# A change to a kernel

A Trainium2 kernel in raw Bass. Each change is traced through the code before it is run; then its result is given, and at the end why.

## The inputs

From the reference program:

~~~python
D_MODEL = 1024
BATCH = 1
SEQ = 512
DEPTH = 2
DEC_BATCH = 8
DEC_SEQ = 1
PAST_LEN = 4096
PAGE_SIZE = 128
N_EVEN = (DEPTH + 1) // 2
N_ODD = DEPTH // 2
D_POOL = D_MODEL // 2
POOL_WINDOWS = (2, 4, 8, 16)
N_POOL_GROUPS = len(POOL_WINDOWS)
POOL_GROUP_DIM = D_POOL // N_POOL_GROUPS
POOL_HIST = max(POOL_WINDOWS) - 1
D_CONV = D_MODEL // 2
CONV_WIDTH = 3
CONV_HIST = CONV_WIDTH - 1
D_IN_EVEN = D_POOL + 3 * D_CONV
D_SGU = D_MODEL
CHUNK = 128
N_SGU_HEADS = 8
SGU_HEAD_DIM = D_SGU // N_SGU_HEADS
N_GROUPS = 4
EXPERTS_PER_GROUP = 4
N_EXPERTS = N_GROUPS * EXPERTS_PER_GROUP
TOP_K = 2
D_EXPERT = 512
EPS = 1e-6
kernel_name = "hybrid_pool_conv_sgu_hmoe_step"
_drawn_inputs = setup_inputs
def setup_inputs(seed: int = 0) -> dict:
    key = jax.random.key(seed)
    ks = jax.random.split(key, 24)
    f32 = jnp.float32
    def nrm(k, shape, scale):
        return jax.random.normal(k, shape, f32) * scale
    return {
        "x_prompt": nrm(ks[0], (BATCH, SEQ, D_MODEL), 1.0),
        "x_sample": nrm(ks[1], (DEC_BATCH, DEC_SEQ, D_MODEL), 1.0),
        "state_pool": nrm(ks[2], (N_EVEN, DEC_BATCH, POOL_HIST, D_POOL), 1.0),
        "state_conv": nrm(ks[3], (N_EVEN, DEC_BATCH, CONV_HIST, D_CONV), 1.0),
        "norm_mix": 1.0 + nrm(ks[4], (DEPTH, D_MODEL), 0.05),
        "w_in_even": nrm(ks[5], (N_EVEN, D_MODEL, D_IN_EVEN), D_MODEL ** -0.5),
        "w_pool": nrm(ks[6], (N_EVEN, N_POOL_GROUPS, POOL_GROUP_DIM, POOL_GROUP_DIM), POOL_GROUP_DIM ** -0.5),
        "pool_scale": 1.0 + nrm(ks[7], (N_EVEN, D_POOL), 0.1),
        "conv_w": nrm(ks[8], (N_EVEN, CONV_WIDTH, D_CONV), CONV_WIDTH ** -0.5),
        "w_out_even": nrm(ks[9], (N_EVEN, D_POOL + D_CONV, D_MODEL), (D_POOL + D_CONV) ** -0.5),
        "w_in_odd": nrm(ks[10], (N_ODD, D_MODEL, 2 * D_SGU), D_MODEL ** -0.5),
        "sgu_norm": 1.0 + nrm(ks[11], (N_ODD, D_SGU), 0.05),
        "w_sgu": nrm(ks[12], (N_ODD, N_SGU_HEADS, CHUNK, CHUNK), CHUNK ** -0.5),
        "b_sgu": 1.0 + nrm(ks[13], (N_ODD, N_SGU_HEADS, CHUNK), 0.1),
        "w_out_odd": nrm(ks[14], (N_ODD, D_SGU, D_MODEL), D_SGU ** -0.5),
        "norm_ffn": 1.0 + nrm(ks[15], (DEPTH, D_MODEL), 0.05),
        "w_router_group": nrm(ks[16], (DEPTH, D_MODEL, N_GROUPS), D_MODEL ** -0.5),
        "b_router_group": nrm(ks[17], (DEPTH, N_GROUPS), 0.01),
        "w_router_expert": nrm(ks[18], (DEPTH, D_MODEL, N_EXPERTS), D_MODEL ** -0.5),
        "b_router_expert": nrm(ks[19], (DEPTH, N_EXPERTS), 0.01),
        "w_gate": nrm(ks[20], (DEPTH, N_EXPERTS, D_MODEL, D_EXPERT), D_MODEL ** -0.5),
        "w_up": nrm(ks[21], (DEPTH, N_EXPERTS, D_MODEL, D_EXPERT), D_MODEL ** -0.5),
        "w_down": nrm(ks[22], (DEPTH, N_EXPERTS, D_EXPERT, D_MODEL), D_EXPERT ** -0.5),
        "norm_final": 1.0 + nrm(ks[23], (D_MODEL,), 0.05),
    }
def setup_inputs(seed=0):
    import zlib
    import numpy as np
    out = dict(_drawn_inputs(seed))
    spreads = {}
    factors = {'b_router_group': 6.733, 'b_router_expert': 4.366}
    for name, (base, spread) in spreads.items():
        noise = np.random.default_rng([zlib.crc32(name.encode()), seed]).standard_normal(out[name].shape)
        drawn = base * np.exp(spread * noise) if base else spread * noise
        out[name] = __import__('jax').numpy.asarray(drawn.astype(out[name].dtype))
    for name, factor in factors.items():
        out[name] = (out[name] * factor).astype(out[name].dtype)
    return out
~~~

## The kernel

This version passes the check below. Parts that the changes do not touch are left out, as marked.

~~~python
from contextlib import ExitStack
from functools import partial
import concourse.bass as bass
from concourse import mybir
F32 = mybir.dt.float32
F32R = mybir.dt.float32r
BF16 = mybir.dt.bfloat16
I32 = mybir.dt.int32
U32 = mybir.dt.uint32
ALU = mybir.AluOpType
ACT = mybir.ActivationFunctionType
AX_X = mybir.AxisListType.X
P = 128
D = 1024
# ... lines 15 to 18 left out
NT = 5
ROWS = [P, P, P, P, NS]
KC = D // P
NG, EPG = 4, 4
NE = NG * EPG
DE = 512
FC = DE // P
# ... lines 26 to 30 left out
GATE, UP, DOWN = range(3)
MAX_OVER = 8
MAX_BLOCKS = NE + MAX_OVER
TABLE = MAX_BLOCKS + 2
BIG = -3.0e38
def need(eng, sem, count):
    if isinstance(count, int) and count <= 0:
        return
    eng.wait_ge(sem, count)
# ... lines 40 to 48 left out
def trunk(nc, x_prompt, x_sample, state_pool, state_conv, norm_mix, w_in_even, w_pool, pool_scale,
# ... lines 50 to 52 left out
    with ExitStack() as ctx:
# ... lines 54 to 67 left out
        wbuf = [[full for full, _ in pair] for pair in wpair]
        wbuf_r = [[rounded for _, rounded in pair] for pair in wpair]
# ... lines 70 to 73 left out
        ident = sb("ident", [P, P])
# ... lines 75 to 96 left out
        rs = sb("rs", [P, 5, NT])
# ... lines 98 to 116 left out
        c16 = sb("c16", [P, 5, NE])
        zero16 = sb("zero16", [P, NE])
        over = prod[:, :, :, :].rearrange("p k t e -> p (k t) e")[:, 0:MAX_OVER, :]
        over2 = sb("over2", [P, MAX_OVER, NE])
# ... lines 121 to 125 left out
        eidx = sb("eidx", [P, NE])
# ... lines 127 to 131 left out
        table = sb("table", [P, 2 * TABLE + 1], I32)
# ... lines 133 to 142 left out
        rT = arena_a[:, 0:KC * T].rearrange("p (c t) -> p c t", c=KC)
        xg = [arena_a[:, k * D:(k + 1) * D] for k in range(2)]
        xT_flat = [arena_a_r[:, k:k + D] for k in (2048, 3072)]
        xT_parts = [v.rearrange("p (c s) -> p c s", c=KC) for v in xT_flat]
        act_g = arena_a[:, 4096:4608]
# ... lines 148 to 153 stand in the diff
        hT_lo = arena_b_r[:, :].rearrange("p (c t) -> p c t", c=KC)
        hT_hi = wbuf_r[0][1][:, :].rearrange("p (c t) -> p c t", c=KC)
        pT_r = arena_a_r[:, :].rearrange("p (m t) -> p m t", m=16)
        pT_hi = [[pT_r[:, 12 + c if c < 4 else 4 + c, :] for c in range(KC)],
                 [hT_lo[:, c, :] for c in range(KC)]]
        b_bc = arena_a[:, 8 * T + 2048:8 * T + 3072].rearrange("p (h t) -> p h t", h=NH)
        xs = arena_c[:, :].rearrange("p (j d) -> p j d", j=NT)
# ... lines 161 to 169 left out
        ps = ctx.enter_context(nc.psum_tensor("ps", [P, 8, 512], F32))
# ... lines 171 to 178 left out
        ld_w = [[[sem(f"ld_w{l}{k}{p}") for p in range(2)] for k in range(3)] for l in range(2)]
# ... lines 180 to 194 left out
        wo_done, x_upd = sem("wo_done"), sem("x_upd")
# ... lines 196 to 202 left out
        moe = []
        for l in range(2):
            moe.append({k: sem(f"m{l}_{k}") for k in (
                "onehot", "id_mm", "ids_f", "ids", "xT_mm", "xT_hi", "xT_lo", "h1_mm", "silu", "h3_mm", "hid", "hT_mm", "hT_hi", "hT_lo",
                "gate_hi", "gate_lo", "up_hi", "up_lo", "down_hi", "down_lo",
                "y_mm", "y_out")})
            moe[l]["turn"] = sem(f"m{l}_turn")
            moe[l]["ld_x"] = [sem(f"m{l}_ld_x{p}") for p in range(2)]
            moe[l]["st_y"] = [sem(f"m{l}_st_y{p}") for p in range(2)]
        ld_y = [sem(f"ld_y{j}") for j in range(NT)]
        y_add, results_in = sem("y_add"), sem("results_in")
# ... lines 214 to 216 left out
        quarter_buf = [wbuf[0][0], wbuf[1][0], wbuf[0][0], wbuf[1][0]]
        quarter_lo = [wbuf_r[0][0], wbuf_r[1][0], wbuf_r[0][0], wbuf_r[1][0]]
        chunk_hi = wbuf_r[1][1][:, :].rearrange("p (m c n) -> p m c n", m=4, c=KC)
        half_buf = [wbuf[2][0], wbuf[2][1]]
        half_lo = [wbuf_r[2][0], wbuf_r[2][1]]
        half_hi = [wbuf_r[0][0], wbuf_r[1][1]]
        OUT_ORDER = [[0, 4, 1, 5, 2, 6, 3, 7], list(range(KC))]
# ... lines 224 to 228 left out
        def tok(j):
            return slice(j * P, j * P + ROWS[j])
        def in_cols(w, q):
            return w[0].rearrange("(c p) n -> p c n", p=P)[:, :, q * 512:(q + 1) * 512]
        def as_kn(buf, k):
            return buf[:, 0:4096].rearrange("p (c n) -> p c n", c=k)
        def chunk_of(buf, m):
            return as_kn(buf, KC)[:, :, m * P:(m + 1) * P]
        def piece_of(buf, p):
# ... lines 238 to 246 stand in the diff
        def run_blocks(eng, l, body):
            eng.wait_ge(table_ok, l + 1)
            pairs = load_pairs(eng)
            for b in range(3):
                body(b, b % 2, b, False)
            with eng.Fori(2, pairs) as i:
                body(2 * i - 1, 1, i, False)
                body(2 * i, 0, i, False)
            body(2 * pairs - 1, 1, pairs, True)
            return pairs
        def before_same(b, par, i):
            return b // 2 if isinstance(b, int) else (i - 1 if par == 1 else i)
        def half_up(b, i):
            return (b + 1) // 2 if isinstance(b, int) else i
        def ring_slot(kind, par, g):
# ... lines 262 to 267 stand in the diff
        def small_loads(sp):
            sp.dma_start(raw_hist, state_pool[0].rearrange("b t c -> (b t) c")).then_inc(ld_hist, 16)
            sp.dma_start(raw_chist, state_conv[0].rearrange("b t c -> (b t) c")).then_inc(ld_hist, 16)
            sp.dma_start(raw_ws, w_sgu[0].rearrange("h t s -> t h s")).then_inc(ld_ws, 16)
            sp.dma_start(wpool_sb[:, :, :], w_pool[0].rearrange("g c d -> c g d")).then_inc(ld_small, 16)
            for l in range(2):
                sp.dma_start(wr[:, l, :, 0:NG], w_rg[l].rearrange("(c p) e -> p c e", p=P)).then_inc(ld_small, 16)
                sp.dma_start(wr[:, l, :, NG:], w_re[l].rearrange("(c p) e -> p c e", p=P)).then_inc(ld_small, 16)
            sp.dma_start(br[:, :, 0:NG], b_rg.partition_broadcast(P)).then_inc(ld_small, 16)
            sp.dma_start(br[:, :, NG:], b_re.partition_broadcast(P)).then_inc(ld_small, 16)
            sp.dma_start(w00[:, :], w_sgu[0, :, 0, 0:1].rearrange("h a -> (h a)").partition_broadcast(NS),
                          allow_slow_non_contiguous=True).then_inc(ld_small, 16)
        @block.sync
        def _(sp):
            xp = x_prompt[0].rearrange("(j p) d -> j p d", p=P)
            for j in range(NT):
                src = xp[j] if j < 4 else x_sample.rearrange("b s d -> (b s) d")
                sp.dma_start(x[0:ROWS[j], j, :], src).then_inc(ld_x[j], 16)
            def projections(l, w_in, w_out):
# ... lines 287 to 298 stand in the diff
                for h in range(2):
                    if l == 1:
                        sp.wait_ge(moe[0]["y_mm"], 4 * pairs - 2 + 2 * h)
                    sp.dma_start(as_kn(half_buf[h], KC),
                                 w_out[0].rearrange("(c p) n -> p c n", p=P)[:, :, h * 512:(h + 1) * 512]
                                 ).then_inc(ld_out[h], 16)
                for n in range(2, 4):
# ... lines 306 to 339 stand in the diff
            projections(1, w_in_odd, w_out_odd)
            experts_of(1)
            yp = y_prompt[0].rearrange("(j p) d -> j p d", p=P)
            for j in range(NT):
                if j < BY_POOL:
                    sp.wait_ge(fin_pool, j + 1)
                else:
                    sp.wait_ge(fin_done, j - BY_POOL + 1)
                dst = yp[j] if j < 4 else y_sample.rearrange("b s d -> (b s) d")
                sp.dma_start(dst, x[0:ROWS[j], j, :]).then_inc(fin_st, 16)
            sp.wait_ge(fin_st, 16 * NT)
            sp.wait_ge(out_st, 16 * 6)
            sp.wait_ge(state_st, 32)
        @block.gpsimd
        def _(pool):
            step = Chain(pool, const_step)
            step(pool.memset(ident[:, :], 0.0))
            step(pool.affine_select(out=ident[:, :], in_=ident[:, :], compare_op=ALU.not_equal, fill=1.0,
# ... lines 358 to 370 left out
            pool.iota(eidx[:, :], [[1, NE]], base=0, channel_multiplier=0, **flt)
# ... lines 372 to 397 left out
            for l in range(2):
                m = moe[l]
# ... lines 400 to 411 left out
                def gather_rows(b, par):
                    pool.wait_ge(m["ids"], b + 1)
                    if not isinstance(b, int):
                        pool.sem_inc(m["turn"], 1)
                    pool.indirect_dma_start(
                        out=xg[par], out_offset=None, in_=xrows[:, :],
                        in_offset=bass.IndirectOffsetOnAxis(ap=ids[:, par:par + 1], axis=0)
# ... lines 419 to 424 left out
                def body(b, par, i, last):
# ... lines 426 to 428 left out
                    if isinstance(b, int) and b == 0:
                        return
                    pool.wait_ge(m["y_out"], b)
# ... lines 432 to 438 stand in the diff
                pool.wait_ge(m["st_y"][1], 16 * pairs)
                pool.wait_ge(m["ld_x"][0], 16 * pairs + 16)
# ... lines 441 to 443 left out
                for j in range(NT):
                    for k in range(2):
# ... lines 446 to 448 left out
                        pool.indirect_dma_start(
                            out=yg[q % 8][0:ROWS[j], :], out_offset=None, in_=yrows[:, :],
                            in_offset=bass.IndirectOffsetOnAxis(ap=slots[0:ROWS[j], k, j:j + 1],
# ... lines 452 to 457 left out
                if l == 0:
                    for j in range(NT):
                        pool.wait_ge(tile_hi, NT + j + 1)
                        pool.tensor_tensor(hT_lo[:, :, tok(j)], hT[:, :, tok(j)], hT_hi[:, :, tok(j)].bitcast(F32),
                                           ALU.subtract).then_inc(tile_lo, 1)
        @block.tensor
        def _(pe):
            def transpose_tile(ph, j, src, first_bank):
                for c in range(KC):
                    last = pe.transpose(ps[:, first_bank + c // 4, (c % 4) * P:(c % 4) * P + ROWS[j]],
                                        src[0:ROWS[j], c * P:(c + 1) * P], ident[0:ROWS[j], 0:ROWS[j]])
                return last
            def normed_tile(ph, j):
                n = NT * ph + j
                if ph % 2:
                    pe.wait_ge(x_upd, NT * (ph // 2) + j + 1)
# ... lines 474 to 479 left out
                transpose_tile(ph, j, (xs, x)[ph % 2][:, j, :], 4 + 2 * (j % 2)).then_inc(tr_done, 1)
            def split_product(out, stationary, moving, chunks=range(KC), before=None, opens=True, closes=True):
                terms = [(k, a, b) for k in chunks for a, b in ((0, 0), (0, 1), (1, 0))]
                for i, (k, a, b) in enumerate(terms):
                    if before and i % 3 == 0:
                        before(i // 3)
                    last = pe.matmul(out, stationary[a](k), moving[b](k), start=(opens and i == 0),
                                     stop=(closes and i == len(terms) - 1))
                return last
# ... lines 489 to 513 left out
            def project_out(l, ready):
                for j in range(NT):
                    ready(j)
                    pair = 2 * (j % 2)
                    need(pe, x_upd, NT * l + j - 1 if j >= 2 else 0)
                    for h in range(2):
                        last = split_product(ps[0:ROWS[j], pair + h, :],
                                             (lambda k: pT_hi[l][k][:, tok(j)], lambda k: pT_r[:, k, tok(j)]),
                                             (lambda k: as_kn(half_hi[h], KC)[:, k, :],
                                              lambda k: as_kn(half_lo[h], KC)[:, k, :]),
                                             OUT_ORDER[l], partial(chunk_ready, l, h) if j == 0 else None)
                    last.then_inc(wo_done, 1)
# ... lines 526 to 532 left out
            def router(l, j):
# ... lines 534 to 536 left out
                need(pe, lg_done, NT * l + j)
                for k in range(KC):
                    last = pe.matmul(ps[0:ROWS[j], (4, 6)[j % 2], 0:NG + NE], rT[:, k, tok(j)],
                                     wr[:, l, k, :], start=(k == 0), stop=(k == KC - 1))
                last.then_inc(lg_mm, 1)
            def ranks(l):
                pe.wait_ge(rank_in, l + 1)
                for j in range(NT):
                    for i in range(j + 1):
                        pe.matmul(ps[:, 4, j * NE:(j + 1) * NE], ones_b[:, :] if i < j else before_b[:, :],
                                  pairs_b[:, i, :], start=(i == 0), stop=(i == j), skip_group_check=True)
                for i in range(NT):
                    last = pe.matmul(ps[:, 5, 0:NE], ones_b[:, :], pairs_b[:, i, :], start=(i == 0), stop=(i == NT - 1))
                last.then_inc(rank_mm, 1)
            def experts_blocks(l):
                m = moe[l]
                def rows_T(b, par):
# ... lines 554 to 567 stand in the diff
                                      range(4 * g, 4 * g + 4), opens=(g == 0), closes=(g == 1)).then_inc(done, 1)
                def gate(b, par):
                    first_product(GATE, b, par, m["h1_mm"])
                def up(b, par):
                    first_product(UP, b, par, m["h3_mm"])
                def hidden_T(b):
# ... lines 574 to 597 stand in the diff
                    for j in range(NT):
                        last = pe.matmul(ps[:, 7, 4 * par:4 * par + 2], onehot[:, par, j, :], tok_id[:, j, :],
# ... lines 600 to 605 left out
                def body(b, par, i, last):
                    nonlocal before_x
                    first = isinstance(b, int) and b == 0
                    pe.wait_ge(m["xT_lo"], b + 1)
                    need(pe, m["silu"], b)
                    gate(b, par)
                    if not first:
                        hidden_T(b - 1)
                    if not last:
                        numbers(b + 2, par)
                    need(pe, m["hid"], b)
                    up(b, par)
                    if not last:
# ... lines 619 to 628 stand in the diff
                nv = NV if c < 4 else 5
                last = pe.transpose(ps[:, 0, c * NV:c * NV + nv], raw_vec[0:nv, c * P:(c + 1) * P],
                                    ident[0:nv, 0:nv])
            last.then_inc(vec_t, 1)
            def extra0(n):
                if n == 2:
# ... lines 635 to 637 left out
                    for g in range(4):
                        pe.transpose(ps[:, 4, g * NS * PH:(g + 1) * NS * PH], raw_hist[:, g * P:(g + 1) * P],
                                     ident[0:NS * PH, 0:NS * PH])
                    for g in range(4):
                        last = pe.transpose(ps[:, 5, g * NS * CH:(g + 1) * NS * CH],
                                            raw_chist[:, g * P:(g + 1) * P], ident[0:NS * CH, 0:NS * CH])
                    last.then_inc(vec_t, 1)
                if n == 6:
                    pe.wait_ge(ld_ws, 16)
                    for h in range(NH):
                        last = pe.transpose(ps[:, 6 + h // 4, (h % 4) * P:(h % 4 + 1) * P],
                                            raw_ws[:, h, :], ident[:, :])
                    last.then_inc(vec_t, 1)
                if n == 20:
                    pe.wait_ge(z_done, 4)
                    for g in range(4):
                        last = pe.transpose(ps[0:CH + NS, 4, g * P:(g + 1) * P],
                                            pT[:, 12 + g, SEQ - CH:T], ident[:, :])
                    last.then_inc(ost_t, 1)
                if n in POOL_AFTER:
# ... lines 658 to 664 left out
                    need(pe, ya_done, g - 1)
# ... lines 666 to 713 left out
        def _(act):
# ... lines 715 to 719 left out
            def root(ph, j, src):
                n = NT * ph + j
                r = slice(0, ROWS[j])
                act.activation(junk[r, :], src, ACT.Square, accum_out=ss[r, ph, j:j + 1]).then_inc(sq_done, 1)
# ... lines 724 to 735 left out
            def hi_tile(l, j):
                ph = 2 * l
                act.wait_ge(ev_d, NT * ph + j + 1)
                act.wait_ge(ev_a, NT * ph + j + 1)
                act.copy(hT_hi[:, :, tok(j)], hT[:, :, tok(j)]).then_inc(tile_hi, 1)
            def hi_chunk(l, c):
                q, m = c // 4, c % 4
                act.wait_ge(ld_in[q], 16 * (l + 1))
                act.copy(chunk_hi[:, m, :, :], chunk_of(quarter_buf[q], m)).then_inc(w_hi, 1)
            def hi_piece(l, h, p):
                act.wait_ge(ld_out[h], 16 * (l + 1))
                act.copy(piece_of(half_hi[h], p), piece_of(half_buf[h], p)).then_inc(wo_hi[h], 1)
# ... lines 748 to 754 left out
            def convolved_hi(g):
                act.wait_ge(yb_done, g + 1)
                act.copy(pT_hi[0][4 + g], pT[:, 4 + g, :]).then_inc(p_hi, 1)
            def take_projection(l, func):
                for n, (q, m, part) in enumerate(PRODUCTS):
# ... lines 760 to 770 left out
                    if l == 0 and n == 22:
                        act.wait_ge(ost_t, 1)
                        act.copy(ost_z, ps[0:CH + NS, 4, :]).then_inc(ost_e, 1)
                    if l == 0 and n == 26:
                        act.wait_ge(ost_t, 2)
                        act.copy(ost_u, ps[0:PH + NS, 5, :]).then_inc(ost_e, 1)
# ... lines 777 to 786 left out
            def v_square(j):
                r = slice(0, ROWS[j])
                act.wait_ge(v_cp, j + 1)
                need(act, v_sq, j)
                act.activation(junk[r, :], xs[r, j, :], ACT.Square, accum_out=ss[r, 4, j:j + 1]).then_inc(v_sq, 1)
            def exponentials(l):
                act.wait_ge(ex_in, l + 1)
                act.activation(ex[:, :, :], ex[:, :, :], ACT.Exp).then_inc(ex_out, 1)
            def experts_blocks(l):
                m = moe[l]
# ... lines 797 to 828 stand in the diff
                    hi_up(0, 0, 1, g)
                def body(b, par, i, last):
                    first = isinstance(b, int) and b == 0
# ... lines 832 to 834 left out
                    act.wait_ge(m["h1_mm"], 2 * b + 2)
                    need(act, m["hid"], b)
                    act.activation(act_g, ps[:, 0, :], ACT.Silu).then_inc(m["silu"], 1)
                    if not first:
                        hidden_hi(b - 1)
                        hi_down(b - 1, 1 - par, n, 1)
                    if not last:
                        hi_gate(b + 1, 1 - par, n + 1, 0)
# ... lines 843 to 857 stand in the diff
            act.wait_ge(consts, 1)
            fetch_root_table()
# ... lines 860 to 868 left out
            for l in range(2):
# ... lines 870 to 877 left out
                else:
                    for n, (c0, c1, j) in enumerate(MIXED):
                        act.wait_ge(mix_done, n + 1)
                        act.copy(hT_lo[:, c0:c1, tok(j)], pT[:, c0:c1, tok(j)]).then_inc(p_hi, 1)
                    act.wait_ge(vn_done, NT)
                    act.dma_start(v_p[0, 0], xs[:, 3, :]).then_inc(out_st, 16)
                    act.dma_start(v_s[0].rearrange("b s d -> (b s) d"), xs[0:NS, 4, :]).then_inc(out_st, 16)
                ph = 2 * l + 1
                fetch_root_table()
                for j in range(NT):
                    act.wait_ge(x_upd, NT * l + j + 1)
                    root(ph, j, x[0:ROWS[j], j, :])
# ... lines 890 to 896 stand in the diff
                    for c in range(4):
                        hi_chunk(1, c)
# ... lines 899 to 907 left out
            for j in range(NT):
                r = slice(0, ROWS[j])
# ... lines 910 to 914 left out
                if 1 <= j <= BY_POOL:
                    act.wait_ge(fin_rs, j)
                    act.activation(x[:, j - 1, :], x[:, j - 1, :], ACT.Copy, scale=rs[:, 4, j - 1:j]
                                   ).then_inc(fin_scaled, 1)
        @block.vector
        def _(dve):
            step = Chain(dve, dve_step)
            def scale_rows(ph, j):
                n = NT * ph + j
                r = slice(0, ROWS[j])
                dve.wait_ge(rt_done, n + 1)
                dve.reciprocal(rs[r, ph, j:j + 1], rt[r, ph, j:j + 1]).then_inc(rc_done, 1)
                dve.wait_ge(rc_done, n + 1)
                if ph % 2 == 0:
                    dve.tensor_scalar(xs[r, j, :], x[r, j, :], rs[r, ph, j:j + 1], None, ALU.mult
# ... lines 930 to 938 stand in the diff
                return vecT[:, 0:4, row:row + 1].to_broadcast([P, 4, n])
            def evacuate(ph, j, dst):
                n = NT * ph + j
                row = (0, 2, 1, 3)[ph]
                dve.wait_ge(tr_done, n + 1)
                src = ps[:, 4 + 2 * (j % 2), :].rearrange("p (c t) -> p c t", c=4)[:, :, 0:ROWS[j]]
                dve.tensor_tensor(dst[:, 0:4, tok(j)], src, gain(row, ROWS[j]), ALU.mult).then_inc(ev_d, 1)
            def bc(ap, shape):
                return ap.to_broadcast(shape)
            def first_best(src, top, onehot):
                s = [P, 5 * NT, 4]
                step(dve.tensor_reduce(top, src, AX_X, ALU.max))
                step(dve.tensor_tensor(eq[:, :, :], src, bc(top.unsqueeze(2), s), ALU.is_equal))
# ... lines 952 to 954 left out
            def one_hot(l, b, par, e=None):
                m = moe[l]
                need(dve, m["id_mm"], b - 1)
# ... lines 958 to 960 left out
                else:
                    first = table_f[:, bass.ds(TABLE + b, 1)]
                dve.scalar_tensor_tensor(out=onehot[:, par, :, :], in0=bc(rank1[:, :, bass.ds(e, 1)], s),
                                         scalar=first, in1=bc(count1[:, :].unsqueeze(1), s),
                                         op0=ALU.subtract, op1=ALU.is_equal).then_inc(m["onehot"], 1)
            def token_numbers(l, b, par):
                m = moe[l]
                dve.wait_ge(m["id_mm"], b + 1)
                need(dve, m["xT_mm"], b - 1)
# ... lines 970 to 972 left out
                dve.tensor_copy(ids[:, par:par + 1], ids_f[:, par:par + 1]).then_inc(m["ids"], 1)
            def rows_T(l, b):
# ... lines 975 to 980 stand in the diff
                first_best(lg[:, :, :].rearrange("p t (a j) -> p (t a) j", j=4), best[:, 0, :], flat[0])
                step.aside(dve.tensor_tensor(goh[:, :, :], oh[:, 0, :, 0, :],
# ... lines 983 to 1000 left out
                cnt = ps[:, 5, 0:NE]
                rank = ps[:, 4, 0:NT * NE].rearrange("p (t e) -> p t e", t=NT)
                sE = [P, NT, NE]
                s2 = [P, 2, NT, NE]
                step(dve.scalar_tensor_tensor(out=rank1[:, :, :], in0=rank, scalar=1.0, in1=pairs_b[:, :, :],
                                              op0=ALU.add, op1=ALU.mult))
                th = over[:, 0:4, :].rearrange("p a e -> p (a e)").rearrange("p (e a) -> p e a", e=NE)
                step(dve.tensor_tensor(th, bc(cnt.unsqueeze(2), [P, NE, 4]),
                                       bc(thr[:, :].unsqueeze(1), [P, NE, 4]), ALU.is_gt))
                one_hot(l, 0, 0)
                one_hot(l, 1, 1)
# ... lines 1012 to 1017 stand in the diff
                sO = [P, MAX_OVER, NE]
                jb = bc(jidx[:, :].unsqueeze(2), sO)
# ... lines 1020 to 1023 left out
                step(dve.tensor_reduce(table_f[:, NE:NE + MAX_OVER], over2[:, :, :], AX_X, ALU.add))
# ... lines 1025 to 1030 left out
                step(dve.tensor_scalar(table_f[:, TABLE + NE:TABLE + MAX_BLOCKS], o8[:, 3, :], float(P), None,
                                       ALU.mult))
                step(dve.tensor_tensor(o8[:, 0, 0:4], bc(ocs[:, NE - 1:NE], [P, 4]), thr2[:, :], ALU.is_gt))
                step(dve.tensor_reduce(table_f[:, 2 * TABLE:], o8[:, 0, 0:4], AX_X, ALU.add))
# ... lines 1035 to 1040 stand in the diff
                yr = rows[:, :, :]
                step(dve.tensor_scalar(yr, rank1[:, :, :], float(P), None, ALU.is_le))
                step(dve.tensor_tensor(yr, yr, bc(dlt.unsqueeze(1), sE), ALU.mult))
# ... lines 1044 to 1055 left out
                step(dve.tensor_scalar(both, e2, 1.0, None, ALU.add))
                step(dve.reciprocal(share, both))
                step(dve.tensor_tensor(gates[:, 0, :], top, share, ALU.mult))
# ... lines 1059 to 1078 stand in the diff
                        one_hot(l, b + 3, 1 - par, e)
                    dve.wait_ge(m["silu"], b + 1)
                    dve.wait_ge(m["h3_mm"], 2 * b + 2)
# ... lines 1082 to 1100 stand in the diff
                for k in range(2):
                    n = 2 * NT * l + 2 * j + k
# ... lines 1103 to 1107 left out
            def add_projection(l, j):
                r = slice(0, ROWS[j])
                dve.wait_ge(wo_done, NT * l + j + 1)
                dve.tensor_tensor(x[r, j, :], x[r, j, :], bank2(2 * (j % 2))[r, :], ALU.add).then_inc(x_upd, 1)
            def logits(l, j):
                r = slice(0, ROWS[j])
                dve.wait_ge(lg_mm, NT * l + j + 1)
                dve.scalar_tensor_tensor(out=lg[r, j, :], in0=ps[r, (4, 6)[j % 2], 0:NG + NE],
                                         scalar=rs[r, 2 * l + 1, j:j + 1], in1=br[r, l, :],
                                         op0=ALU.mult, op1=ALU.add).then_inc(lg_done, 1)
            def after_projection(l):
                ph = 2 * l + 1
                for j in range(NT):
                    add_projection(l, j)
                    if j >= 1:
                        evacuate(ph, j - 1, rT)
                    if j >= 2:
                        logits(l, j - 2)
                    if j == NT - 1:
                        evacuate(ph, j, rT)
                    scale_rows(ph, j)
# ... lines 1129 to 1132 left out
            def low(value_r, value, hi, done):
                dve.tensor_tensor(value_r, value, hi.bitcast(F32), ALU.subtract).then_inc(done, 1)
            def lo_tile(l, j):
                dve.wait_ge(tile_hi, NT * l + j + 1)
                low(hT_lo[:, :, tok(j)], hT[:, :, tok(j)], hT_hi[:, :, tok(j)], tile_lo)
# ... lines 1138 to 1248 left out
            for j in range(NT):
# ... lines 1250 to 1252 left out
                dve.tensor_copy(xs[r, j, :], bank2(4 + 2 * (j % 2))[r, :]).then_inc(v_cp, 1)
# ... lines 1254 to 1294 left out
            def finish(j):
                r = slice(0, ROWS[j])
                dve.wait_ge(v_rt, 1 + j + 1)
                if j < BY_POOL:
                    dve.reciprocal(rs[r, 4, j:j + 1], rt[r, 4, j:j + 1]).then_inc(fin_rs, 1)
# ... lines 1300 to 1330 left out
~~~

## The check

Each version is built for the chip and then run in the instruction-level simulator with its race detector on. The run must end, and the outputs must be finite and agree with the reference within bounds. A version can fail by a data race, a semaphore race, a deadlock, NaN or inf, wrong values, a read of memory that it has not written, or a refusal by the build. The simulator fills memory that was never written with NaN and refuses most reads of bytes that still belong to an earlier tile.

## Change 1, to the kernel above

~~~diff
--- before.py
+++ after.py
@@ -148,6 +148,8 @@
         hid = arena_a[:, 4608:5120]
         hidT_flat = [arena_a_r[:, k:k + DE] for k in (5120, 5632)]
         hidT_parts = [v.rearrange("p (c s) -> p c s", c=FC) for v in hidT_flat]
+        hidT_last_flat = [v[:, 0:DE] for v in xT_flat]
+        hidT_last = [v.rearrange("p (c s) -> p c s", c=FC) for v in hidT_last_flat]
         yg = [arena_a[:, k * D:(k + 1) * D] for k in range(8)]
         hT = arena_b[:, :].rearrange("p (c t) -> p c t", c=KC)
         yo = [arena_b[:, k * D:(k + 1) * D] for k in range(2)]
@@ -238,9 +240,7 @@
             return as_kn(buf, KC)[:, 2 * p:2 * p + 2, :]
         def after_products(c):
             return 2 * c - 4
-        def expert_view(w, l):
-            return w[l].rearrange("e (c p) n -> e p c n", p=P)
-        experts = [[expert_view(w, l) for w in (w_gate, w_up, w_down)] for l in range(2)]
+        experts = [[w[l].rearrange("e (p c) n -> e p c n", p=P) for w in (w_gate, w_up, w_down)] for l in range(2)]
         def load_pairs(eng):
             return NE // 2 + eng.value_load(table[0:1, 2 * TABLE:2 * TABLE + 1], min_val=0,
                                             max_val=MAX_OVER // 2)
@@ -262,6 +262,8 @@
             return ring[(g if par == 1 else 2 + g) if kind == GATE else
                         (2 + g if par == 1 else g) if kind == UP else
                         (g if par == 1 else 2 + g)]
+        ebuf = [wbuf[GATE][::-1], wbuf[UP], wbuf[DOWN]]
+        ebuf_r = [wbuf_r[GATE][::-1], wbuf_r[UP], wbuf_r[DOWN]]
         def group_of(buf, g):
             return buf[:, g * GROUP:(g + 1) * GROUP]
         block = ctx.enter_context(nc.Block())
@@ -287,12 +289,15 @@
                 def quarter(n):
                     sp.dma_start(as_kn(quarter_buf[n], KC), in_cols(w_in, QUARTERS[l][n])
                                  ).then_inc(ld_in[n], 16)
-                for n in range(2):
-                    if l == 1:
-                        sp.wait_ge(moe[0][("h1_mm", "h3_mm")[n]], 4 * pairs - 2)
-                    quarter(n)
-                    if l == 0 and n == 0:
-                        small_loads(sp)
+                if l == 0:
+                    quarter(0)
+                    small_loads(sp)
+                    quarter(1)
+                else:
+                    sp.wait_ge(moe[0]["h1_mm"], 4 * pairs)
+                    quarter(0)
+                    sp.wait_ge(moe[0]["h3_mm"], 4 * pairs - 2)
+                    quarter(1)
                 if l == 1:
                     for j in range(NT):
                         sp.wait_ge(ld_y[j], 32)
@@ -306,34 +311,47 @@
                     sp.wait_ge(mm_done, 32 * l + 8 * (n - 1))
                     quarter(n)
             def load_weights(l, k, par, src):
-                sp.dma_start(as_kn(wbuf[k][par], KC if k < 2 else FC), src).then_inc(ld_w[l][k][par], 16)
+                sp.dma_start(as_kn(ebuf[k][par], KC if k < 2 else FC), src).then_inc(ld_w[l][k][par], 16)
             def experts_of(l):
                 m = moe[l]
                 sp.wait_ge(mm_done, 32 * (l + 1))
-                load_weights(l, 1, 0, experts[l][1][0])
-                load_weights(l, 0, 1, experts[l][0][1])
+                load_weights(l, GATE, 0, experts[l][GATE][0])
+                load_weights(l, UP, 0, experts[l][UP][0])
                 def store_tokens(j):
                     sp.wait_ge(xs_done, NT * (2 * l + 1) + j + 1)
                     sp.dma_start(xrows[j * P:j * P + ROWS[j], :], xs[0:ROWS[j], j, :]).then_inc(xs_st, 16)
                 for j in range(NT - 1):
                     store_tokens(j)
                 sp.wait_ge(wo_done, NT * (l + 1))
-                load_weights(l, 0, 0, experts[l][0][0])
+                load_weights(l, GATE, 1, experts[l][GATE][1])
                 store_tokens(NT - 1)
-                load_weights(l, 2, 0, experts[l][2][0])
+                load_weights(l, DOWN, 0, experts[l][DOWN][0])
                 sp.wait_ge(m["ld_x"][1], 16)
-                load_weights(l, 1, 1, experts[l][1][1])
-                load_weights(l, 2, 1, experts[l][2][1])
+                load_weights(l, UP, 1, experts[l][UP][1])
+                load_weights(l, DOWN, 1, experts[l][DOWN][1])
                 sp.wait_ge(table_ok, l + 1)
                 pairs = load_pairs(sp)
-                with sp.Fori(1, pairs) as i:
-                    for par in range(2):
-                        b = 2 * i + par
-                        e = sp.value_load(table[0:1, bass.ds(b, 1)], min_val=0, max_val=NE - 1)
-                        for k, used in enumerate(("h1_mm", "h3_mm", "y_mm")):
-                            sp.wait_ge(m[used], 2 * b - 2)
-                            load_weights(l, k, par, experts[l][k][bass.ds(e, 1)].rearrange(
-                                "a p c n -> (a p) c n"))
+                def expert_of(b):
+                    return sp.value_load(table[0:1, bass.ds(b, 1)], min_val=0, max_val=NE - 1)
+                def weights_of(k, e):
+                    return experts[l][k][bass.ds(e, 1)].rearrange("a p c n -> (a p) c n")
+                def next_weights(b, par):
+                    e, before = expert_of(b), expert_of(b - 1)
+                    sp.wait_ge(m["h1_mm"], 2 * b - 2)
+                    load_weights(l, GATE, par, weights_of(GATE, e))
+                    sp.wait_ge(m["h3_mm"], 2 * b - 2)
+                    load_weights(l, UP, par, weights_of(UP, e))
+                    if not (isinstance(b, int) and b == 2):
+                        sp.wait_ge(m["y_mm"], 2 * b - 4)
+                        load_weights(l, DOWN, 1 - par, weights_of(DOWN, before))
+                next_weights(2, 0)
+                with sp.Fori(2, pairs) as i:
+                    next_weights(2 * i - 1, 1)
+                    next_weights(2 * i, 0)
+                next_weights(2 * pairs - 1, 1)
+                e = expert_of(2 * pairs - 1)
+                sp.wait_ge(m["y_mm"], 4 * pairs - 4)
+                load_weights(l, DOWN, 1, weights_of(DOWN, e))
                 return pairs
             projections(0, w_in_even, w_out_even)
             pairs = experts_of(0)
@@ -432,7 +450,7 @@
                     pool.dma_start(yrows[bass.ds((b - 1) * P, P), :], yo[1 - par]
                                    ).then_inc(m["st_y"][1 - par], 16)
                 pairs = run_blocks(pool, l, body)
-                pool.wait_ge(m["y_out"], 2 * pairs)
+                pool.wait_ge(m["y_out"], 2 * pairs + 1)
                 pool.dma_start(yrows[bass.ds((2 * pairs - 1) * P, P), :], yo[1]
                                ).then_inc(m["st_y"][1], 16)
                 pool.wait_ge(m["st_y"][0], 16 * pairs)
@@ -554,14 +572,14 @@
                     pe.wait_ge(m["ld_x"][par], 16 * (before_x + 1))
                     for c in range(KC):
                         last = pe.transpose(ps[:, 5 + c // 4, (c % 4) * P:(c % 4 + 1) * P],
-                                            xg[par][:, c * P:(c + 1) * P], ident[:, :])
+                                            xg[par].rearrange("s (p c) -> s c p", c=KC)[:, c, :], ident[:, :])
                     last.then_inc(m["xT_mm"], 1)
                 def first_product(kind, b, par, done):
                     lo = m["gate_lo" if kind == GATE else "up_lo"]
                     for g in range(2):
                         pe.wait_ge(lo, 2 * b + g + 1)
                         parts = [v.rearrange("p (c n) -> p c n", c=4)
-                                 for v in (ring_slot(kind, par, g), group_of(wbuf_r[kind][par], g))]
+                                 for v in (ring_slot(kind, par, g), group_of(ebuf_r[kind][par], g))]
                         split_product(ps[:, kind, :],
                                       (lambda k: xT_parts[0][:, k, :], lambda k: xT_parts[1][:, k, :]),
                                       (lambda k: parts[0][:, k - 4 * g, :], lambda k: parts[1][:, k - 4 * g, :]),
@@ -574,24 +592,33 @@
                     need(pe, m["hid"], b + 1)
                     need(pe, m["hT_lo"], b)
                     for c in range(FC):
-                        last = pe.transpose(ps[:, 4, c * P:(c + 1) * P], hid[:, c * P:(c + 1) * P], ident[:, :])
+                        last = pe.transpose(ps[:, 4, c * P:(c + 1) * P],
+                                            hid.rearrange("s (p c) -> s c p", c=FC)[:, c, :], ident[:, :])
                     last.then_inc(m["hT_mm"], 1)
-                def down(b, par):
+                def down_group(b, par, g, hid_T, bank):
+                    need(pe, m["down_lo"], 2 * b + g + 1)
+                    parts = [v.rearrange("p (c n) -> p c n", c=2)
+                             for v in (ring_slot(DOWN, 1 - par, g), group_of(ebuf_r[DOWN][par], g))]
+                    for k in (2 * g, 2 * g + 1):
+                        for h in range(2):
+                            cols = slice(h * 512, (h + 1) * 512)
+                            last = split_product(
+                                ps[:, bank + h, :],
+                                (lambda k: hid_T[0][:, k, :], lambda k: hid_T[1][:, k, :]),
+                                (lambda k: parts[0][:, k - 2 * g, cols], lambda k: parts[1][:, k - 2 * g, cols]),
+                                range(k, k + 1), opens=(k == 0), closes=(k == FC - 1))
+                    last.then_inc(m["y_mm"], 1)
+                def down(b, par, between=None):
                     need(pe, m["hT_lo"], b + 1)
                     need(pe, m["y_out"], b)
+                    down_group(b, par, 0, hidT_parts, 2)
+                    if between:
+                        between()
+                    down_group(b, par, 1, hidT_parts, 2)
+                def down_last(b):
+                    pe.wait_ge(m["hT_lo"], b + 1)
                     for g in range(2):
-                        need(pe, m["down_lo"], 2 * b + g + 1)
-                        parts = [v.rearrange("p (c n) -> p c n", c=2)
-                                 for v in (ring_slot(DOWN, 1 - par, g), group_of(wbuf_r[DOWN][par], g))]
-                        for k in (2 * g, 2 * g + 1):
-                            for h in range(2):
-                                cols = slice(h * 512, (h + 1) * 512)
-                                last = split_product(
-                                    ps[:, 2 + h, :],
-                                    (lambda k: hidT_parts[0][:, k, :], lambda k: hidT_parts[1][:, k, :]),
-                                    (lambda k: parts[0][:, k - 2 * g, cols], lambda k: parts[1][:, k - 2 * g, cols]),
-                                    range(k, k + 1), opens=(k == 0), closes=(k == FC - 1))
-                        last.then_inc(m["y_mm"], 1)
+                        down_group(b, 1, g, hidT_last, 0)
                 def numbers(b, par):
                     pe.wait_ge(m["onehot"], b + 1)
                     need(pe, m["ids_f"], b)
@@ -619,10 +646,9 @@
                         before_x = (b + 1) // 2 if isinstance(b, int) else i
                         rows_T(b + 1, 1 - par)
                     if not first:
-                        down(b - 1, 1 - par)
+                        down(b - 1, 1 - par, partial(hidden_T, b) if last else None)
                 pairs = run_blocks(pe, l, body)
-                hidden_T(2 * pairs - 1)
-                down(2 * pairs - 1, 1)
+                down_last(2 * pairs - 1)
             pe.wait_ge(consts, 1)
             pe.wait_ge(ld_vec, 16 * 5)
             for c in range(KC):
@@ -797,32 +823,41 @@
                 def rows_T(b):
                     need(act, m["xT_mm"], b + 1)
                     act.copy(xT_flat[0], bank2(5)).then_inc(m["xT_hi"], 1)
-                def hidden_hi(b):
+                def hidden_hi(b, last=False):
                     act.wait_ge(m["hT_mm"], b + 1)
-                    need(act, m["y_mm"], 2 * b)
-                    act.copy(hidT_flat[0], ps[:, 4, :]).then_inc(m["hT_hi"], 1)
+                    if last:
+                        act.wait_ge(m["h3_mm"], 2 * b + 2)
+                    else:
+                        need(act, m["y_mm"], 2 * b)
+                    act.copy((hidT_last_flat if last else hidT_flat)[0], ps[:, 4, :]).then_inc(m["hT_hi"], 1)
                 def result(b, par, stored):
                     act.wait_ge(m["y_mm"], 2 * b + 2)
                     need(act, m["st_y"][par], 16 * stored)
                     act.copy(yo[par], bank2(2)).then_inc(m["y_out"], 1)
+                def last_result(b, stored):
+                    act.wait_ge(m["y_mm"], 2 * b + 2)
+                    act.wait_ge(m["st_y"][1], 16 * stored)
+                    act.copy(yo[1][:, 0:512], ps[:, 0, :]).then_inc(m["y_out"], 1)
                 def hi_gate(b, par, n, g):
                     act.wait_ge(ld_w[l][GATE][par], 16 * n)
                     need(act, m["h3_mm"], 2 * b - 1 + g)
-                    act.copy(ring_slot(GATE, par, g), group_of(wbuf[GATE][par], g)).then_inc(m["gate_hi"], 1)
+                    act.copy(ring_slot(GATE, par, g), group_of(ebuf[GATE][par], g)).then_inc(m["gate_hi"], 1)
                 def hi_up(b, par, n, g):
                     act.wait_ge(ld_w[l][UP][par], 16 * n)
                     need(act, m["y_mm"], 2 * b - 3 + g)
-                    act.copy(ring_slot(UP, par, g), group_of(wbuf[UP][par], g)).then_inc(m["up_hi"], 1)
+                    act.copy(ring_slot(UP, par, g), group_of(ebuf[UP][par], g)).then_inc(m["up_hi"], 1)
                 def hi_down(b, par, n, g):
                     act.wait_ge(ld_w[l][DOWN][par], 16 * n)
                     act.wait_ge(m["h1_mm"], 2 * b + 3 + g)
-                    act.copy(ring_slot(DOWN, 1 - par, g), group_of(wbuf[DOWN][par], g)).then_inc(m["down_hi"], 1)
-                def hi_down_last(b, g):
-                    act.wait_ge(ld_w[l][DOWN][1], 16 * pairs)
-                    act.wait_ge(m["h1_mm"], 2 * b + 2)
-                    act.copy(ring_slot(DOWN, 0, g), group_of(wbuf[DOWN][1], g)).then_inc(m["down_hi"], 1)
+                    act.copy(ring_slot(DOWN, 1 - par, g), group_of(ebuf[DOWN][par], g)).then_inc(m["down_hi"], 1)
+                def hi_down_last(b, n, g):
+                    act.wait_ge(ld_w[l][DOWN][1], 16 * n)
+                    act.wait_ge(m["h3_mm"], 2 * b + 1 + g)
+                    act.copy(ring_slot(DOWN, 0, g), group_of(ebuf[DOWN][1], g)).then_inc(m["down_hi"], 1)
+                act.wait_ge(wo_done, NT * (l + 1))
                 for g in range(2):
                     hi_gate(0, 0, 1, g)
+                exponentials(l)
                 act.wait_ge(xs_st, 16 * NT * (l + 1))
                 rows_T(0)
                 for g in range(2):
@@ -843,15 +878,16 @@
                         hi_gate(b + 1, 1 - par, n + 1, 1)
                         rows_T(b + 1)
                         hi_up(b + 1, 1 - par, n + 1, 0)
+                    if last:
+                        for g in range(2):
+                            hi_down_last(b, n, g)
+                        hidden_hi(b, last=True)
                     if not first:
                         result(b - 1, 1 - par, (b - 1) // 2 if isinstance(b, int) else i - 1)
                     if not last:
                         hi_up(b + 1, 1 - par, n + 1, 1)
                 pairs = run_blocks(act, l, body)
-                for g in range(2):
-                    hi_down_last(2 * pairs - 1, g)
-                hidden_hi(2 * pairs - 1)
-                result(2 * pairs - 1, 1, pairs - 1)
+                last_result(2 * pairs - 1, pairs - 1)
             tables = Chain(act, table_in)
             def fetch_root_table():
                 tables(act.activation(root_eps[:, :], eps[:, :], ACT.Sqrt))
@@ -890,7 +926,6 @@
                     if j >= 1:
                         evacuate(ph, j - 1, rT)
                 evacuate(ph, NT - 1, rT)
-                exponentials(l)
                 experts_blocks(l)
                 if l == 0:
                     fetch_root_table()
@@ -930,9 +965,7 @@
                                       ).then_inc(xs_done, 1)
                     return
                 dve.wait_ge(ld_gffn, 16 * (ph // 2 + 1))
-                dve.scalar_tensor_tensor(out=xs[r, j, :],
-                                         in0=x[r, j, :],
-                                         scalar=rs[r, ph, j:j + 1],
+                dve.scalar_tensor_tensor(out=xs[r, j, :], in0=x[r, j, :], scalar=rs[r, ph, j:j + 1],
                                          in1=g_ffn[r, :],
                                          op0=ALU.mult, op1=ALU.mult).then_inc(xs_done, 1)
             def gain(row, n):
@@ -975,6 +1008,12 @@
                 m = moe[l]
                 dve.wait_ge(m["xT_hi"], b + 1)
                 low(xT_flat[1], bank2(5), xT_flat[0], m["xT_lo"])
+            def lo_group(l, kind, b, par, g):
+                m = moe[l]
+                hi, lo = (("gate_hi", "gate_lo"), ("up_hi", "up_lo"), ("down_hi", "down_lo"))[kind]
+                dve.wait_ge(m[hi], 2 * b + g + 1)
+                low(group_of(ebuf_r[kind][par], g), group_of(ebuf[kind][par], g),
+                    ring_slot(kind, 1 - par if kind == DOWN else par, g), m[lo])
             def route(l):
                 s16 = [P, NT, NG, EPG]
                 flat = [oh[:, k, :, :, :].rearrange("p t a j -> p (t a) j") for k in range(2)]
@@ -1012,6 +1051,7 @@
                 token_numbers(l, 0, 0)
                 token_numbers(l, 1, 1)
                 one_hot(l, 2, 0)
+                lo_group(l, GATE, 0, 0, 0)
                 step(dve.tensor_reduce(ov, th, AX_X, ALU.add))
                 step(dve.tensor_tensor_scan(ocs, ov, zero16[:, :], 0.0, ALU.add, ALU.add))
                 step(dve.tensor_tensor(oex, ocs, ov, ALU.subtract))
@@ -1035,6 +1075,9 @@
                 step(dve.tensor_copy(table_f[:, 0:NE], eidx[:, :]))
                 dve.tensor_copy(table[:, :], table_f[:, :]).then_inc(table_ok, 1)
                 rows_T(l, 0)
+                lo_group(l, GATE, 0, 0, 1)
+                for g in range(2):
+                    lo_group(l, UP, 0, 0, g)
                 step(dve.tensor_scalar(big, oex, float(NE - 1), float(P), ALU.add, ALU.mult))
                 step(dve.scalar_tensor_tensor(out=dlt, in0=eidx[:, :], scalar=float(P), in1=big,
                                               op0=ALU.mult, op1=ALU.subtract))
@@ -1059,20 +1102,19 @@
                 step(dve.tensor_tensor(gates[:, 1, :], gates[:, 0, :], e2, ALU.mult))
             def experts_blocks(l):
                 m = moe[l]
-                def hidden_lo(b):
+                def hidden_lo(b, parts=hidT_flat):
                     dve.wait_ge(m["hT_hi"], b + 1)
-                    low(hidT_flat[1], ps[:, 4, :], hidT_flat[0], m["hT_lo"])
-                def lo_group(kind, b, par, g):
-                    hi, lo = (("gate_hi", "gate_lo"), ("up_hi", "up_lo"), ("down_hi", "down_lo"))[kind]
-                    dve.wait_ge(m[hi], 2 * b + g + 1)
-                    low(group_of(wbuf_r[kind][par], g), group_of(wbuf[kind][par], g),
-                        ring_slot(kind, 1 - par if kind == DOWN else par, g), m[lo])
+                    low(parts[1], ps[:, 4, :], parts[0], m["hT_lo"])
+                def last_result(b, stored):
+                    dve.wait_ge(m["y_mm"], 2 * b + 2)
+                    dve.wait_ge(m["st_y"][1], 16 * stored)
+                    dve.tensor_copy(yo[1][:, 512:1024], ps[:, 1, :]).then_inc(m["y_out"], 1)
                 def body(b, par, i, last):
                     first = isinstance(b, int) and b == 0
                     if not first:
-                        lo_group(DOWN, b - 1, 1 - par, 0)
+                        lo_group(l, DOWN, b - 1, 1 - par, 0)
                         hidden_lo(b - 1)
-                        lo_group(DOWN, b - 1, 1 - par, 1)
+                        lo_group(l, DOWN, b - 1, 1 - par, 1)
                     if not last:
                         token_numbers(l, b + 2, par)
                         e = dve.value_load(table[0:1, bass.ds(b + 3, 1)], min_val=0, max_val=NE - 1)
@@ -1082,19 +1124,16 @@
                     need(dve, m["hT_mm"], b)
                     dve.tensor_tensor(hid, act_g, ps[:, 1, :], ALU.mult).then_inc(m["hid"], 1)
                     if not last:
-                        lo_group(GATE, b + 1, 1 - par, 0)
+                        lo_group(l, GATE, b + 1, 1 - par, 0)
                         rows_T(l, b + 1)
-                        lo_group(GATE, b + 1, 1 - par, 1)
-                        lo_group(UP, b + 1, 1 - par, 0)
-                        lo_group(UP, b + 1, 1 - par, 1)
-                for g in range(2):
-                    lo_group(GATE, 0, 0, g)
-                for g in range(2):
-                    lo_group(UP, 0, 0, g)
+                        lo_group(l, GATE, b + 1, 1 - par, 1)
+                        lo_group(l, UP, b + 1, 1 - par, 0)
+                        lo_group(l, UP, b + 1, 1 - par, 1)
                 pairs = run_blocks(dve, l, body)
-                for g in range(2):
-                    lo_group(DOWN, 2 * pairs - 1, 1, g)
-                hidden_lo(2 * pairs - 1)
+                lo_group(l, DOWN, 2 * pairs - 1, 1, 0)
+                hidden_lo(2 * pairs - 1, hidT_last_flat)
+                lo_group(l, DOWN, 2 * pairs - 1, 1, 1)
+                last_result(2 * pairs - 1, pairs - 1)
             def combine(l, j):
                 r = slice(0, ROWS[j])
                 dve.wait_ge(ld_y[j], 32 * (l + 1))
~~~

### Trace

1. The diff, hunk by hunk.
- `hidT_last_flat`/`hidT_last`: the first 512 columns of each `xT_flat` half, arena_a 2048–2560 and 3072–3584.
- `experts`: contraction rows split as `(p c)` instead of `(c p)`.
- `ebuf`/`ebuf_r`: GATE halves swapped.
- `projections`: waits for quarters 0 and 1 of layer 1.
- `experts_of`: load order, plus a rotated loop with DOWN one block late.
- Pool: the final `y_out` wait becomes `2 * pairs + 1`.
- PE: strided transposes, `down_group`, `between`, and `down_last` in banks 0 and 1.
- ACT: `hidden_hi(last)`, `last_result`, `hi_down_last`, a `wo_done` wait, and `exponentials` moved.
- DVE: `lo_group` hoisted, with four calls in `route`, and `last_result`.
- The `scale_rows` edit only reflows a line.

2. Layout. Does the contraction still match? A gate or up weight row at partition p, chunk c is d = 8p + c. The transpose of `xg[par].rearrange("s (p c) -> s c p", c=KC)[:, c, :]` puts column 8p + c on partition p. For down, f = 4p + c, and `hid` is read with the same split. The free stride is 8 or 4 fp32 elements along one partition, so dim 0 still carries the partitions. The terms match.

3. Swapped GATE buffers. `ebuf[GATE][0]` is `wbuf[0][1]`, the `hT_hi` storage. It is loaded after `mm_done` 32(l+1), as the old `load_weights(l, 0, 1, ...)` was. `ebuf[GATE][1]` is `wbuf[0][0]`, the `half_hi[0]` storage, loaded after `wo_done`. For layer 1, quarter 0 overwrites `wbuf[0][0]`, last used by gate(2·pairs−1). The wait `h1_mm >= 4 * pairs` covers that. Quarter 1 overwrites UP 0, last used by block 2·pairs−2, and `h3_mm >= 4 * pairs - 2` covers it.

4. Load loop with pairs = 8. `next_weights(2,0)` loads GATE 2 and UP 2 at h1 and h3 >= 2, which means block 0 is done. At i = 2, b = 3 loads DOWN of block 2 into half 0 at `y_mm >= 2`, after block 0's down. A middle trip, b = 8: GATE waits for 14, and DOWN of block 7 goes into half 1 at 12, which is block 5 done. The tail, b = 15: DOWN 14 waits for 26 (block 12), then DOWN 15 waits for 28 (block 13). PE raises h1, h3 and y in the same order as SP asks for them, so no cycle forms here.

5. The early `hi_gate(0,0)`. It used to follow a load issued after `wo_done` and also followed `exponentials`. Now its load needs only `mm_done`, and `act.wait_ge(wo_done, NT * (l + 1))` restores the first condition. The addresses of `ring` are left out, so an overlap with `rT` cannot be decided from the printed lines. Could the hoisted lo calls deadlock? `gate_hi` 1 comes before ACT waits for `ex_in`. `rows_T(l, 0)` still precedes the remaining lo calls, and ACT performs `rows_T(0)` before `hi_up`. No printed dependency turns back.

6. Ring slots at the last block, b = 15, par 1. `hi_down_last` writes `ring_slot(DOWN, 0, g)` = ring[2+g], which UP with par 1 used. Its wait is `h3_mm >= 2b+1+g` = 31, 32, exactly group g of up(15). The load count n must be 8. The uses `hi_down(b - 1, 1 - par, n, 1)` and `hi_gate(..., n + 1, ...)` agree with n = i = pairs, although the line that sets n is left out.

7. Last hidden rows. ACT writes `hidT_last_flat[0]` over xT after `h3_mm >= 32`, when gate and up have both read xT. DVE follows through `hT_hi`. The transpose `hidden_T(15)` sits between the two groups of down(14). It needs `hid` 16, which DVE gives without needing down(14), and `hT_lo` 15, which frees bank 4. So there is no cycle. `down_last` writes banks 0 and 1. It waits for `hT_lo` 16, which follows `hid` and therefore both reads of those banks.

8. Last output. ACT copies bank 0 to columns 0–511 of `yo[1]`, and DVE copies bank 1 to columns 512–1023. Both wait for `y_mm` 32 and `st_y[1]` 16·7 = 112. Banks and columns are disjoint. The total of `y_out` is 15 from `result` (blocks 0–14) plus 2, so 17, and the pool's final wait `2 * pairs + 1` = 17 matches.

9. `y_out` now has two incrementing engines. Which earlier waits can the new increment meet? Pool's body at b = 15 does `pool.wait_ge(m["y_out"], b)`, 15, before storing `yo[0]` for block 14. The 15th increment should be ACT's `result(14)`.
In the last ACT body the order is `hi_down_last`, `hidden_hi(b, last=True)`, then `result(b - 1, ...)`. After `hidden_hi`, DVE can run `hidden_lo`; `hi_down_last` has already supplied both down groups. PE then runs `down_last`, whose only waits are `hT_lo` 16 and `down_lo`. Unlike `down`, it has no `need(pe, m["y_out"], b)`. So `y_mm` can reach 32 with ACT still inside `result(14)`.

10. Does another wait in DVE's `last_result` close this? `st_y[1] >= 112` covers the store of block 13, which pool issues in body(14), at `y_out` 14, ahead of the wait for 15. `y_mm` 32 gives PE's progress, whose latest link to ACT is `hT_hi` 16, before `result(14)`. So DVE may raise `y_out` from 14 to 15 before ACT writes `yo[0]`. Pool's wait for 15 would then pass, and its DMA would read `yo[0]` unfinished. The Trainium skill says engines run independently and are ordered only through semaphores, and nothing orders these two increments. In likely timing ACT is first: one 1024-column copy against DVE work, 24 matmuls and a bank read. The values would then be right, while the ordering stays unproved.

11. Remaining places. PE's `down(14)` waits for `y_out` 14, and DVE's increment follows that in PE order, so it is safe. The `yg` gathers over arena_a come after `y_out` 17, hence after `down_last`. Layer 1 uses separate semaphores and repeats the same pattern.

12. Weighing. The layout, buffers, load counts and ring reuse close. The fault found is the wait for `y_out` 2·pairs−1, which either ACT's `result` or DVE's `last_result` can satisfy. It is an ordering fault visible to a race detector even when values come out right. A semaphore race is forecast, first in layer 0. The remaining doubt is whether the detector judges by possible orders or only by the one that occurs.

Verdict before the run: it fails with a semaphore race (chance of passing: 30 in 100).

### Result

The version failed with a semaphore race.

~~~text
SemaphoreRace: DVE (I-6999) increments semaphore 207:m0_y_out from 16 to 17 and is not ordered after Pool (I-7752)'s wait for it >= 15, which can be met by Activation (I-5656) (incremented it to 15) and also by this update: on hardware the wait may pass after either.
~~~

## Trying a fix

Steps 9 and 10 found this fault. Pool's wait for m0_y_out >= 15 counts ACT's `result(14)`, while DVE's `last_result` makes the reported increment, 16 to 17, unordered after both. DVE must first wait for that fifteenth increment, `y_out >= b` with b = 15.

~~~diff
--- before.py
+++ after.py
@@ -1109,4 +1109,5 @@
                     dve.wait_ge(m["y_mm"], 2 * b + 2)
                     dve.wait_ge(m["st_y"][1], 16 * stored)
+                    dve.wait_ge(m["y_out"], b)
                     dve.tensor_copy(yo[1][:, 512:1024], ps[:, 1, :]).then_inc(m["y_out"], 1)
                 def body(b, par, i, last):
~~~

DVE cannot raise `y_out` before ACT has made 15, so its increment follows every increment that Pool's wait counted. ACT's own sixteenth follows in program order, and the total stays 17. `result(14)` needs only `y_mm` 30 and earlier stores, so no cycle forms. Layer 1 gets the same line. The remaining risk is a hidden fault in layer 1 or in left-out lines. Chance of passing: 85 in 100.

The patched version passed the check.

The run confirms that the race is gone and that no hidden fault shows in either layer; the patched version was not run on a chip. The patch cures the fault: DVE waits for ACT's fifteenth increment. It gives up only the overlap of DVE's half copy with `result(14)`. A `y_out` wait in `down_last`, as `down` has, would order it too, but would hold back the matmuls as well.

## Why change 1 failed

The rule behind the message is this: where one engine's increment is meant to meet a wait, another engine's increment which that wait does not count and which could satisfy it by mistake must be ordered after that wait or after the increments it counts. Before change 1 only ACT's `result` raised `y_out`, so program order protected every threshold. On hardware the output could be wrong: the Trainium skill's page "Trainium Architecture — The Big Picture" says engines synchronize only through semaphores. No run showed such wrong data.

The trace in hindsight. Steps 9 and 10 decided it, and they hold. The result settles step 12's doubt: the detector judged by possible order, since DVE's update came after ACT's in that run. The patched version passed with the total of `y_out` unchanged, as step 8 counts it. Steps 5 and 6 left the `ring` addresses and the line setting n open because those lines are left out; the failing report concerns neither, and the patched version passed with both untouched.

To carry over. When a change lets a second engine increment a semaphore that earlier waits already count on, check every earlier threshold, not only the final total: the new increment must be ordered after each earlier wait that it could satisfy by mistake, or after the increments which that wait counts.
